# A change to a kernel

A Trainium2 kernel in raw Bass. Each change is traced through the code before it is run; then its result is given, and at the end why.

## The inputs

From the reference program:

~~~python
D_MODEL = 2048
BATCH = 1
SEQ = 512
DEPTH = 1
D_MIX = D_MODEL
WIDTH_A = D_MIX // 2
WIDTH_B = D_MIX - WIDTH_A
CHUNK = 128
HEADS_A = 8
DH_A = WIDTH_A // HEADS_A
HEADS_B = 16
DH_B = WIDTH_B // HEADS_B
Q_BLOCK = 128
EPS = 1e-6
SPLIT_SIZES = (WIDTH_A, WIDTH_A, WIDTH_A, WIDTH_B, WIDTH_B, WIDTH_B, WIDTH_B, HEADS_B)
D_IN = sum(SPLIT_SIZES)
DEPTH_2 = 2
GRID_W = 64
CTX_LEN = 256
GLA_HEADS = 4
GLA_DK = 256
GLA_DV = 256
GLA_KEY_W = GLA_HEADS * GLA_DK
GLA_VAL_W = GLA_HEADS * GLA_DV
GLA_GATE_RANK = 16
GLA_TAU = 16.0
GLA_CHUNK = 64
CONV_W = D_MODEL // 2
CONV_K = 3
POOL_W = D_MODEL
POOL_WINDOWS = (2, 4, 8, 16)
POOL_GROUP = POOL_W // len(POOL_WINDOWS)
E_SIZES = (GLA_KEY_W, GLA_VAL_W, GLA_GATE_RANK, GLA_GATE_RANK, GLA_KEY_W, GLA_VAL_W,
           CONV_W, CONV_W, CONV_W, CONV_W)
E_IN = sum(E_SIZES)
E_STATE_COLS = GLA_KEY_W + GLA_VAL_W + 2 * GLA_GATE_RANK
E_MIX = GLA_VAL_W + CONV_W
O_IN = 2 * POOL_W
LN_EPS = 1e-5
_drawn_inputs = setup_inputs
def setup_inputs(seed=0):
    out = dict(first_inputs(seed))
    for name, value in second_inputs(seed + 1).items():
        if name != "x":
            out[name + "_2"] = value
    return out
def setup_inputs(seed=0):
    import zlib
    import numpy as np
    out = dict(_drawn_inputs(seed))
    spreads = {}
    factors = {'b_ada': 4.917,
     'ln_v_b': 8.0,
     'ctx_2': 8.0,
     'c_ctx_2': 8.0,
     'b_ada_2': 6.424,
     'w_gate_f_2': 8.0,
     'b_gate_f_2': 8.0,
     'w_gate_b_2': 8.0,
     'b_gate_b_2': 8.0,
     'gla_norm_w_2': 47.913,
     'pool_scale_2': 46.305}
    for name, (base, spread) in spreads.items():
        noise = np.random.default_rng([zlib.crc32(name.encode()), seed]).standard_normal(out[name].shape)
        drawn = base * np.exp(spread * noise) if base else spread * noise
        out[name] = jnp.asarray(drawn.astype(out[name].dtype))
    for name, factor in factors.items():
        out[name] = (out[name] * factor).astype(out[name].dtype)
    return out
~~~

## The kernel

This version passes the check below. Parts that the changes do not touch are left out, as marked.

~~~python
import numpy as np
import concourse.bass as bass
from concourse import mybir
P = 128
D = 2048
S = 512
SC = 256
KT = D // P
GC = 512
NT = S // P
NTC = SC // P
EPS, LN_EPS = 1e-6, 1e-5
ALPHA = float(np.float32(4.0 ** 0.25))
TAU = 16.0
HEADS_A, HEADS_B, DH_B = 8, 16, 64
# ... lines 16 to 18 left out
RING = 4
RAW = 4
NEG = -1.0e30
B1, E_IN = "w_in", "w_in_e_2"
def plan():
    g = []
    def add(name, w, col, n, mode, operand, kt=KT, tile0=0, tok=S, width=GC):
# ... lines 26 to 49 left out
    for i in range(4):
        g.append(dict(name="pool", i=i, n=4, w=f"w_pool_2.{i}", col=0, width=GC, mode="T", operand=6,
                      kt=4, tile0=4 * i, tok=S, part=None))
    add("wo3", "w_out_o_2", 0, 4, "T", 7)
    first = {}
    kc = 0
    for n, x in enumerate(g):
        x["kc"] = kc
# ... lines 58 to 69 stand in the diff
N_START = 8
VEC = {}
_at = 0
# ... lines 73 to 76 left out
NVEC = _at
T_ENTER, T_LOGIT, T_DIAGONAL = 1, 4, 3
T_LEVEL = [2 if n % 3 == 2 and n < 12 else 1 for n in range(2 * len(LEVELS))]
# ... lines 80 to 92 stand in the diff
AT_RT, AT_WG, AT_VE, AT_ST, AT_VH, AT_G, AT_E, AT_M, AT_AM, AT_R, AT_QB = (
    2048, 2560, 3072, 7168, 8192, 9216, 10240, 11264, 13312, 15360, 15872)
AT_CONV, CONV_SLOTS = 3072, 7
# ... lines 96 to 98 left out
class Build:
    def __init__(self, nc, A, out):
# ... lines 101 to 106 left out
        self.Y = sb("Y", [P, KT, S])
        self.w_raw = sb("w_raw", [P, RAW, 2, GC])
        self.w_hi = sb("w_hi", [P, RING, GC], f32r)
        self.w_lo = sb("w_lo", [P, RING, GC], f32r)
# ... lines 111 to 117 left out
        self.small = sb("small", [P, 96])
        self.arena = sb("arena", [P, ARENA])
        self.ps = nc.alloc_psum_tensor("ps", [P, 8, GC], f32)
        c = self.const
        self.ident, self.ones = c[:, 0:P], c[:, P:2 * P]
# ... lines 123 to 127 left out
        self.f_sp = nc.dram_tensor("f_spill", (HEADS_B, S), f32, kind="Internal").ap()
        self.s_sp = nc.dram_tensor("state_spill", (P, GLA_HEADS, 4 * DK), f32, kind="Internal").ap()
        self.c_sp = nc.dram_tensor("conv_spill", (P, 2 * GLA_HEADS, 4 * S), f32, kind="Internal").ap()
        self.sems = {}
        self.bank_free = [self.sem("even_banks_free"), self.sem("odd_banks_free")]
        self.w_in = [self.sem(f"weights_in_{i}") for i in range(RAW)]
        self.a_in = [self.sem(f"modulation_in_{i}") for i in range(2)]
        self.start_in = [self.sem(f"start_in_{i}") for i in range(8)]
    def at(self, word, *shape):
        n = 1
        for k in shape:
            n *= k
        assert word + n <= ARENA, (word, shape)
        v = self.arena[:, word:word + n]
        if len(shape) == 2:
            v = v.rearrange("p (a b) -> p a b", a=shape[0])
        if len(shape) == 3:
            v = v.rearrange("p (a b c) -> p a b c", a=shape[0], b=shape[1])
        return v
    def sem(self, name):
        if name not in self.sems:
            self.sems[name] = self.nc.alloc_semaphore(name)
        return self.sems[name]
    def weight(self, g):
        name, _, part = g["w"].partition(".")
        w = self.A[name]
        w = w[0, int(part)] if part else w[0]
        return w.rearrange("(k p) n -> p k n", p=P)
def ordinal(n):
    return sum(x["part"] is not None for x in GROUPS[:n])
# ... lines 158 to 160 left out
def tmp_uses(n):
    return sum(x["name"] in TMP_USERS for x in GROUPS[:n])
def sync_program(B, sp):
    A, sem, at = B.A, B.sem, B.at
    rows = B.Y[:, 15, :].rearrange("p (r c) -> p r c", c=P)
# ... lines 166 to 194 left out
    for n in range(64):
        pair, kt = divmod(n, KT)
# ... lines 197 to 210 left out
    def weights(n, m, r=0):
        g = GROUPS[n]
        slot = (g["kc"] // 2 + m) % RAW
        if g["kc"] + 2 * m >= 2 * RAW:
            sp.wait_ge(sem("lo_done"), r * 8 + (g["kc"] + 2 * m - 2 * RAW + 2))
        tiles = slice(2 * m, 2 * m + 2) if isinstance(r, int) else bass.ds(r * 8 + 2 * m, 2)
        sp.dma_start(B.w_raw[:, slot, :, 0:g["width"]],
                     B.weight(g)[:, tiles, g["col"]:g["col"] + g["width"]]).then_inc(B.w_in[slot], 16)
    def modulation(n, m):
        part, o = GROUPS[n]["part"], ordinal(n)
# ... lines 221 to 230 left out
        before = n and GROUPS[n - 1]["part"] is not None
# ... lines 232 to 248 left out
    def residual(n):
        i = GROUPS[n]["i"]
        if i == 0:
            if GROUPS[n]["name"] == "wo2":
                sp.wait_ge(sem("conv_done"), 8)
            sp.wait_ge(sem("spilled"), 16 * (1 + ("wo1", "wo2", "wo3").index(GROUPS[n]["name"])))
            sp.wait_ge(B.bank_free[(n - 1) % 2], (n - 1) // 2 + 1)
# ... lines 256 to 270 stand in the diff
        sp.dma_start(B.s_sp.rearrange("p h w -> p (h w)"), at(AT_STO, 1, 4096)[:, 0, :]).then_inc(sem("states_spilled"), 16)
    def head_loads(i):
        at_int = isinstance(i, int)
        gate_weights(B, sp, at(AT_WG, 2, DK), slice(0, DK) if at_int else bass.ds(i * DK, DK), sem("head_in"))
        sp.dma_start(at(AT_ST, 1, 4 * DK)[:, 0, :], B.s_sp[:, i, :] if at_int else
                     B.s_sp[:, bass.ds(i, 1), :].rearrange("p o w -> p (o w)")).then_inc(sem("head_in"), 16)
    def beside_store(k, i):
        sp.wait_ge(sem("beside_left"), i * 8 + (4 * k + 8))
        rows = B.c_sp[:, 2 * i + k, :] if isinstance(i, int) else \
            B.c_sp[:, bass.ds(i * 2 + k, 1), :].rearrange("p o w -> p (o w)")
        sp.dma_start(rows, B.a_raw[:, :, :, :].rearrange("p a b c -> p (a b c)")).then_inc(sem("beside_stored"), 16)
    def head_turn(i):
        g = GROUPS[FIRST["beside"]]
        for m in range(KT):
            slot = (g["kc"] // 2 + m) % RAW
            sp.wait_ge(sem("lo_done"), i * 32 + (g["kc"] + 2 * m - 2 * RAW + 2))
            col = g["col"] + m // 8 * GC
# ... lines 288 to 302 left out
    def conv_loads(i, m):
# ... lines 304 to 308 left out
        if 0 <= j < 8:
            if j >= CONV_SLOTS:
                sp.wait_ge(sem("conv_done"), j - CONV_SLOTS + 1)
# ... lines 312 to 318 stand in the diff
    sp.dma_start(at(AT_BS, 1, HEADS_A * P)[:, 0, :],
                 A["b_s"].rearrange("o h t -> o (h t)").to_broadcast([P, HEADS_A * P])).then_inc(sem("bs_in"), 16)
    names = [x["name"] for x in GROUPS]
    for n, name in enumerate(names):
        g = GROUPS[n]
        if name == "beside":
            if g["i"] == 0:
# ... lines 326 to 331 stand in the diff
            for r, v in enumerate(("ln_v_g", "ln_v_b")):
                sp.dma_start(at(TMP, 2, 1024)[:, r, :], A[v].to_broadcast([P, 1024])).then_inc(sem("ln_rows_in"), 16)
        stream(n, middles.get(n))
        if name == "q" and g["i"] == 0:
            sp.wait_ge(sem("f_summed"), 1)
            sp.dma_start(B.f_sp, B.arena[96:112, AT_F:AT_F + S]).then_inc(sem("f_spilled"), 16)
            sp.wait_ge(sem("f_spilled"), 16)
            for b in range(NT):
                sp.dma_start(at(AT_FQ, NT, HEADS_B)[:, b, :],
                             B.f_sp[:, b * P:(b + 1) * P].rearrange("h p -> p h")).then_inc(sem("f_cols_in"), 16)
# ... lines 342 to 359 left out
def start_step(n):
    pair, kt = divmod(n, KT)
    return 34 * pair + 2 + 2 * (kt + 1)
def pool_program(B, pool):
    nc, sem, at = B.nc, B.sem, B.at
# ... lines 365 to 377 left out
def scalar_program(B, act):
    nc, sem, at, ps, Y = B.nc, B.sem, B.at, B.ps, B.Y
    ACT = mybir.ActivationFunctionType
    f32 = mybir.dt.float32
    Act = nc.scalar.activation
# ... lines 383 to 387 left out
            act.wait_ge(sem("w_used"), c - RING + 1)
        Act(B.w_hi[:, c % RING, 0:width], B.w_raw[:, raw, c % 2, 0:width], ACT.Copy).then_inc(sem("hi_done"), 1)
    def ahead(n):
        c, k, width = GROUPS[n]["kc"], GROUPS[n]["kt"], GROUPS[n]["width"]
        after = GROUPS[n + 1]["width"] if n + 1 < len(GROUPS) else 0
        if k == KT and after == width:
            with act.Fori(0, 2) as r:
                for t in range(c + 4, c + 12):
                    raw = t // 2 % RAW
                    if t % 2 == 0:
                        act.wait_ge(B.w_in[raw], r * 16 + 16 * (t // (2 * RAW) + 1))
                    act.wait_ge(sem("w_used"), r * 8 + (t - RING + 1))
                    Act(B.w_hi[:, t % RING, 0:width], B.w_raw[:, raw, t % 2, 0:width],
                        ACT.Copy).then_inc(sem("hi_done"), 1)
        else:
            for t in range(c + 4, c + k):
                high_tile(t, width)
            if after:
                for t in range(c + k, c + k + 4):
                    high_tile(t, after)
    def conv_ahead(n):
        for t in range(KT):
            high_tile(GROUPS[n]["kc"] + 4 + t, GC)
            for j in range(8):
                if CONV_AT[j] == (GROUPS[n]["i"], t):
                    act.wait_ge(sem(f"conv_in_{j}"), 16)
                    x = at(AT_CONV, CONV_SLOTS, 4, S)[:, j % CONV_SLOTS, 3, :]
                    Act(x, x, ACT.Silu).then_inc(sem("conv_gate"), 1)
# ... lines 416 to 418 left out
            act.wait_ge(sem("w_used"), last)
# ... lines 420 to 426 left out
    def from_y(operand, first=0, tiles=KT):
# ... lines 428 to 461 left out
    Act(B.vec[:, 0:48], B.vec[:, 0:48], ACT.Silu).then_inc(sem("vec_ready"), 1)
    for t in range(KT):
        act.wait_ge(sem("turned"), t + 1)
        Act(Y[:, t, :], ps[:, 1 + t % 4, :], ACT.Copy).then_inc(sem("x_turned"), 1)
    norm(0)
    from_mod(0)
    for s in range(4):
        high_tile(s, GC)
    for n, g in enumerate(GROUPS):
        name, i = g["name"], g["i"]
        if name == "beside":
# ... lines 473 to 478 stand in the diff
            ahead(n)
        bank = 4 * (n % 2)
        free = B.bank_free[n % 2]
        if name not in DVE_EVAC:
            act.wait_ge(sem("w_used"), g["kc"] + g["kt"])
        banks = ps[:, bank:bank + 4, :]
        if name == "va":
            Act(at(AT_VA, NT, 1024)[:, :, i * GC:(i + 1) * GC], banks, ACT.Gelu).then_inc(free, 1)
            if i == 1:
                act.wait_ge(sem("value_variance"), 1)
                Act(B.small[:, 0:4], B.small[:, 0:4], ACT.Sqrt).then_inc(sem("value_deviation"), 1)
        if name == "f":
# ... lines 491 to 493 left out
            Act(f, ps[96:112, bank, :], ACT.Identity, bias=B.bf[96:112, :]).then_inc(free, 1)
# ... lines 495 to 500 left out
        if name == "q":
            Act(Y[:, 8 + 4 * i:12 + 4 * i, :], banks, ACT.Copy, scale=DH_B ** -0.5).then_inc(free, 1)
        if name == "k":
            Act(at(AT_K, 8, S)[:, 4 * i:4 * i + 4, :], banks, ACT.Copy).then_inc(free, 1)
        if name == "v":
            Act(at(AT_V, NT, 1024)[:, :, i * GC:(i + 1) * GC], banks, ACT.Copy).then_inc(free, 1)
            if i == 1:
# ... lines 508 to 518 stand in the diff
            from_y(1)
        if name == "wo1" and i == 3:
            from_mod(2, SC)
        if name == "cr":
            Act(B.arena[0:32, AT_RC:AT_RC + SC], ps[0:32, bank, 0:SC], ACT.Copy).then_inc(free, 1)
            norm(1)
        if name == "ck":
            Act(at(AT_KC, NTC, 1024)[:, :, i * GC:(i + 1) * GC], ps[:, bank:bank + 2, :], ACT.Copy).then_inc(free, 1)
        if name == "cv":
            Act(at(AT_VC, NTC, 1024)[:, :, i * GC:(i + 1) * GC], ps[:, bank:bank + 2, :], ACT.Copy).then_inc(free, 1)
# ... lines 529 to 555 left out
    for t in range(NT):
        for j in range(4):
# ... lines 558 to 561 left out
            Act(at(AT_OUT, 2, D)[:, t % 2, j * GC:(j + 1) * GC], ps[:, k % 4, :], ACT.Copy).then_inc(sem("out_taken"), 1)
        nc.scalar.drain().then_inc(sem("out_rows"), 1)
CONV_AT = [(0, 9), (0, 12), (0, 15), (1, 1), (1, 4), (1, 7), (1, 10), (1, 13)]
# ... lines 565 to 596 stand in the diff
    Act = nc.scalar.activation
    tc = at(AT_TC, 8, GC)
# ... lines 599 to 601 left out
    Act(tc, tc, ACT.Exp, scale=-1.0)
    nc.scalar.drain()
    Act(tc, tc, ACT.Ln, bias=1.0).then_inc(sem("ctx_log"), 1)
# ... lines 605 to 608 left out
    Act(at(AT_STO, 8, GC), ps[:, :, :], ACT.Copy).then_inc(sem("states_out"), 1)
def gla_scalar(B, act):
    nc, sem, at, ps, Y = B.nc, B.sem, B.at, B.ps, B.Y
    ACT = mybir.ActivationFunctionType
    Act = nc.scalar.activation
# ... lines 614 to 616 left out
    first = FIRST["beside"]
    kc = GROUPS[first]["kc"]
# ... lines 619 to 622 left out
    with act.Fori(0, GLA_HEADS) as i:
        made = 4
        def high_to(tiles):
            nonlocal made
            while made < tiles:
                c = kc + made
                if c % 2 == 0:
                    act.wait_ge(B.w_in[c // 2 % RAW], i * 64 + 16 * (c // (2 * RAW) + 1))
                act.wait_ge(sem("w_used"), i * 32 + (c - RING + 1))
                Act(B.w_hi[:, c % RING, :], B.w_raw[:, c // 2 % RAW, c % 2, :], ACT.Copy).then_inc(sem("hi_done"), 1)
                made += 1
        def leave(k):
            act.wait_ge(sem("w_used"), i * 32 + (kc + KT * (k + 1)))
# ... lines 636 to 648 left out
        Act(tmp, tmp, ACT.Exp, scale=-1.0)
        high_to(6)
        nc.scalar.drain()
        Act(tmp, tmp, ACT.Ln, bias=1.0).then_inc(sem("g_log"), 1)
# ... lines 653 to 689 left out
def tensor_program(B, pe):
    nc, sem, at, ps, Y = B.nc, B.sem, B.at, B.ps, B.Y
    f32 = mybir.dt.float32
    mm = nc.tensor.matmul
    def turn(out, src, rows=P):
# ... lines 695 to 701 left out
    def tile_products(g, n, slot, t, taken=None, left=None):
        bank = 4 * (n % 2)
        k = g["tile0"] + t
        first, last_t = t == 0, t == g["kt"] - 1
        hi, lo = B.w_hi[:, slot, :], B.w_lo[:, slot, :]
        if g["mode"] == "T":
            w, tok = g["width"], g["tok"]
            for j in range((w + P - 1) // P):
                m = min(P, w - j * P)
                if left:
                    left(j)
                if j == 3 and taken is not None:
                    pe.wait_ge(sem("part_taken"), taken)
                dst = ps[0:m, bank + j, 0:tok]
                cols = slice(j * P, j * P + m)
                mm(dst, hi[:, cols], B.op_hi[:, k, 0:tok], start=first, stop=False)
                mm(dst, hi[:, cols], B.op_lo[:, k, 0:tok], start=False, stop=False)
                last = mm(dst, lo[:, cols], B.op_hi[:, k, 0:tok], start=False, stop=last_t)
        else:
            for j in range(g["tok"] // P):
                if j == 3 and taken is not None:
                    pe.wait_ge(sem("part_taken"), taken)
                dst = ps[:, bank + j, :]
                rows = slice(j * P, j * P + P)
                mm(dst, B.op_hi[:, k, rows], hi, start=first, stop=False)
                mm(dst, B.op_lo[:, k, rows], hi, start=False, stop=False)
                last = mm(dst, B.op_hi[:, k, rows], lo, start=False, stop=last_t)
        return last
# ... lines 730 to 738 left out
            pe.wait_ge(sem("lo_done"), c(g["kc"] + t + 1, 32))
            pe.wait_ge(sem("op_tile"), KT * g["operand"] + g["tile0"] + t + 1)
            tile_products(g, n, (g["kc"] + t) % RING, t, taken if t == 0 else None).then_inc(sem("w_used"), 1)
# ... lines 742 to 761 left out
    rows = Y[:, 15, :].rearrange("p (r c) -> p r c", c=P)
# ... lines 763 to 766 left out
        last = turn(ps[:, 0, r * P:r * P + k], rows[0:k, r, :], k)
# ... lines 768 to 778 left out
        last = turn(ps[:, 5 + h // 4, h % 4 * P:(h % 4 + 1) * P], at(AT_WS_RAW, HEADS_A, P)[:, h, :])
# ... lines 780 to 784 left out
    def run(first, pairs):
        beside = lambda n: [GROUPS[k]["part"] is not None for k in (n - 2, n - 1, n)]
        assert all(beside(first + 2 * k) == beside(first) for k in range(pairs))
        if pairs == 1:
            group(first)
            group(first + 1)
        else:
            with pe.Fori(0, pairs) as r:
                group(first, r)
                group(first + 1, r)
    F = FIRST
    run(F["va"], 1)
    group(F["f"])
# ... lines 798 to 804 stand in the diff
    c_tok = at(AT_CTOK, NTC, D)
    for n in range(F["cr"] - 2, F["cr"]):
        pe.wait_ge(B.bank_free[n % 2], n // 2 + 1)
# ... lines 808 to 822 left out
    run(F["ev"], 1)
    gla_tensor(B, pe, tile_products)
    run(F["egb"], 1)
    run(F["wo2"], 1)
    run(F["wo2"] + 2, 1)
    norm_sums(2)
# ... lines 829 to 835 stand in the diff
    norm_sums(3)
    norm_squares(3)
    for t in range(NT):
# ... lines 839 to 846 left out
def mixer_tensor(B, pe):
    nc, sem, at, ps, Y = B.nc, B.sem, B.at, B.ps, B.Y
    mm = nc.tensor.matmul
    for n in (FIRST["v"], FIRST["v"] + 1):
        pe.wait_ge(B.bank_free[n % 2], n // 2 + 1)
    pe.wait_ge(sem("part_taken"), ordinal(FIRST["v"] + 1))
    pe.wait_ge(sem("value_normed"), 1)
    pe.wait_ge(sem("ws_masked"), 1)
    for h in range(HEADS_A):
        for b in range(NT):
            last = mm(ps[:, h, b * P:(b + 1) * P], at(AT_VA, NT, 1024)[:, b, h * P:(h + 1) * P],
                      at(AT_WST, HEADS_A, P)[:, h, :], start=True, stop=True)
        last.then_inc(sem("mixing"), 1)
    pe.wait_ge(sem("mixed"), HEADS_A)
# ... lines 861 to 901 stand in the diff
    for n in (FIRST["cv"], FIRST["cv"] + 1):
        pe.wait_ge(B.bank_free[n % 2], n // 2 + 1)
    pe.wait_ge(sem("ctx_gates_in"), 64)
    pe.wait_ge(sem("normed"), 8)
    r_c, wg = at(AT_RC, SC), at(AT_WGC, 2, 1024)
    for d in range(2):
        for t in range(NTC):
            for c in range(2):
                last = mm(ps[:, 4 * d + 2 * t + c, :], r_c[0:33, t * P:(t + 1) * P], wg[0:33, d, c * GC:(c + 1) * GC],
# ... lines 911 to 914 left out
    for d in range(2):
        for t in range(NTC):
            for c in range(2):
                bank = 4 * d + 2 * t + c
# ... lines 919 to 924 left out
    keys, vc = at(AT_TC, 2, 2, 1024), at(AT_VC, NTC, 1024)
# ... lines 926 to 933 left out
def gla_tensor(B, pe, tile_products):
    nc, sem, at, ps = B.nc, B.sem, B.at, B.ps
    mm = nc.tensor.matmul
# ... lines 937 to 942 left out
    pe.wait_ge(sem("part_taken"), ordinal(FIRST["ev"] + 1))
    kc = GROUPS[FIRST["beside"]]["kc"]
    with pe.Fori(0, GLA_HEADS) as i:
        used = 0
        def tiles(count):
            nonlocal used
            for _ in range(count):
                k, t = divmod(used, KT)
                g = GROUPS[FIRST["beside"] + k]
                pe.wait_ge(sem("lo_done"), i * 32 + (kc + used + 1))
                def left(bank):
                    pe.wait_ge(sem("beside_left"), i * 8 + (4 * k + bank + 1))
                tile_products(g, 0, (kc + used) % RING, t, left=left if t == 0 else None).then_inc(sem("w_used"), 1)
# ... lines 956 to 1020 left out
def vector_program(B, dve):
    nc, sem, at, ps, Y = B.nc, B.sem, B.at, B.ps, B.Y
    ALU, AX = mybir.AluOpType, mybir.AxisListType
    f32 = mybir.dt.float32
    V = nc.vector
    def low_tile(c, width):
        dve.wait_ge(sem("hi_done"), c + 1)
        if c >= RING:
            dve.wait_ge(sem("w_used"), c - RING + 1)
        V.tensor_tensor(B.w_lo[:, c % RING, 0:width], B.w_raw[:, c // 2 % RAW, c % 2, 0:width],
                        B.w_hi[:, c % RING, 0:width].bitcast(f32), ALU.subtract).then_inc(sem("lo_done"), 1)
    def part_tile(n, t, r=0):
        part, o = GROUPS[n]["part"], ordinal(n)
# ... lines 1034 to 1037 left out
        for v, first in enumerate(vectors):
            col = B.vec[:, first + t:first + t + 1] if isinstance(r, int) else B.vec[:, bass.ds(r * 8 + (first + t), 1)]
            sums = B.acc[:, o % 2, v, :]
            last = V.scalar_tensor_tensor(out=sums, in0=B.a_raw[:, t // 2 % 2, t % 2, :], scalar=col, in1=sums,
                                          op0=ALU.mult, op1=ALU.add)
        last.then_inc(sem("part_tile"), 1)
    def ahead(n):
        g = GROUPS[n]
        c, k, width, part = g["kc"], g["kt"], g["width"], g["part"]
        after = GROUPS[n + 1]["width"] if n + 1 < len(GROUPS) else 0
# ... lines 1048 to 1054 stand in the diff
                    dve.wait_ge(sem("hi_done"), r * 8 + (x + 1))
                    dve.wait_ge(sem("w_used"), r * 8 + (x - RING + 1))
                    V.tensor_tensor(B.w_lo[:, x % RING, 0:width], B.w_raw[:, x // 2 % RAW, x % 2, 0:width],
                                    B.w_hi[:, x % RING, 0:width].bitcast(f32), ALU.subtract).then_inc(sem("lo_done"), 1)
                    if part is not None:
                        part_tile(n, t, r)
        else:
            for t in range(max(k, 4)):
                if t < k - 4:
                    low_tile(c + 4 + t, width)
                elif after:
# ... lines 1066 to 1079 stand in the diff
        x = at(AT_CONV, CONV_SLOTS, 4, S)[:, j % CONV_SLOTS, :, :]
        u, v = (x[:, k, :].rearrange("p (r w) -> p r w", w=GRID_W) for k in (1, 2))
        tap = [B.vec[:, VEC["conv"] + 8 * k + j:VEC["conv"] + 8 * k + j + 1] for k in range(3)]
        V.tensor_tensor(x[:, 1, :], x[:, 1, :], x[:, 2, :], ALU.mult)
        V.tensor_tensor(x[:, 0, :], x[:, 0, :], x[:, 3, :], ALU.mult)
        V.drain()
        V.tensor_scalar(v, u, tap[1], None, ALU.mult)
        V.drain()
        V.scalar_tensor_tensor(out=v[:, :, 1:], in0=u[:, :, :-1], scalar=tap[0], in1=v[:, :, 1:],
                               op0=ALU.mult, op1=ALU.add)
        V.drain()
        V.scalar_tensor_tensor(out=v[:, :, :-1], in0=u[:, :, 1:], scalar=tap[2], in1=v[:, :, :-1],
                               op0=ALU.mult, op1=ALU.add)
        V.drain()
        V.tensor_tensor(Y[:, 8 + j, :], x[:, 2, :], x[:, 0, :], ALU.mult).then_inc(sem("conv_done"), 1)
# ... lines 1095 to 1099 left out
        V.drain().then_inc(sem("part_taken"), 1)
# ... lines 1101 to 1113 left out
            dve.wait_ge(sem("w_used"), last_use(operand - 1))
# ... lines 1115 to 1132 left out
        dve.wait_ge(sem("w_used"), last_use(operand - 1))
# ... lines 1134 to 1157 left out
    for pair in range(4):
# ... lines 1159 to 1183 left out
    V.tensor_tensor(at(AT_WST, HEADS_A, P), ps[:, 5:7, :].rearrange("p b (h t) -> p (b h) t", t=P),
                    B.tri_le.unsqueeze(1).to_broadcast([P, HEADS_A, P]), ALU.mult).then_inc(sem("ws_masked"), 1)
# ... lines 1186 to 1193 left out
    for c in range(4):
        low_tile(c, GC)
    for n, g in enumerate(GROUPS):
        name, i = g["name"], g["i"]
        if name == "beside":
# ... lines 1199 to 1208 stand in the diff
        if name in DVE_EVAC:
            dve.wait_ge(sem("w_used"), g["kc"] + g["kt"])
            V.drain()
        if name == "va" and i == 1:
            for k in range(2):
                dve.wait_ge(B.bank_free[(n - 1 + k) % 2], (n - 1 + k) // 2 + 1)
            va = at(AT_VA, NT, 1024)
# ... lines 1216 to 1229 left out
            rows = at(TMP, 2, 1024)
# ... lines 1231 to 1238 left out
        if name == "f":
# ... lines 1240 to 1246 left out
            V.tensor_scalar(f, B.arena[96:112, AT_FQ:AT_FQ + S], -1.0, None, ALU.mult).then_inc(sem("f_summed"), 1)
        if name == "v" and i == 1:
            dve.wait_ge(sem("bs_in"), 16)
            for h in range(HEADS_A):
                dve.wait_ge(sem("mixing"), h + 1)
                V.tensor_tensor(Y[:, h, :].rearrange("p (b t) -> p b t", t=P),
# ... lines 1253 to 1263 stand in the diff
            if name == "gb" and i == 1:
                split_y(1)
            if name == "egb" and i == 1:
                split_y(4)
        if name in ("wo1", "wo2", "wo3"):
# ... lines 1269 to 1299 left out
        if name == "pool":
            if i == 0:
                m = FIRST["gt"] + 3
                for k in (m - 1, m):
                    dve.wait_ge(B.bank_free[k % 2], k // 2 + 1)
            for t in range(4):
                f = 4 * i + t
                last = V.scalar_tensor_tensor(out=Y[:, f, :], in0=ps[:, bank + t, :],
                                              scalar=B.vec[:, VEC["pool_s"] + f:VEC["pool_s"] + f + 1],
                                              in1=at(AT_GATE, KT, S)[:, f, :], op0=ALU.mult, op1=ALU.mult)
# ... lines 1310 to 1335 stand in the diff
                V.tensor_tensor(diag, diag, B.causal, ALU.add)
                V.drain()
# ... lines 1338 to 1352 stand in the diff
    V = nc.vector
    dve.wait_ge(sem("ctx_log"), 1)
    tc, la, kc = at(AT_TC, 8, GC), at(AT_LAC, 8, GC), at(AT_KC, NTC, 1024)
    for b in range(0, 8, 4):
        V.scalar_tensor_tensor(out=la[:, b:b + 4, :], in0=ps[:, b:b + 4, :], scalar=0.0, in1=tc[:, b:b + 4, :],
                               op0=ALU.min, op1=ALU.subtract)
    V.drain().then_inc(sem("ctx_gates"), 1)
    dve.wait_ge(sem("ctx_decays"), 1)
    for n in (FIRST["ck"], FIRST["ck"] + 1):
        dve.wait_ge(B.bank_free[n % 2], n // 2 + 1)
# ... lines 1363 to 1366 left out
def gla_vector(B, dve):
    nc, sem, at, ps, Y = B.nc, B.sem, B.at, B.ps, B.Y
    ALU = mybir.AluOpType
    V = nc.vector
# ... lines 1371 to 1377 left out
    kc = GROUPS[FIRST["beside"]]["kc"]
    dve.sem_inc(sem("heads_done"), 1)
    with dve.Fori(0, GLA_HEADS) as i:
        made = 4
        def low_to(tiles):
            nonlocal made
            while made < tiles:
                c = kc + made
                dve.wait_ge(sem("hi_done"), i * 32 + (c + 1))
                dve.wait_ge(sem("w_used"), i * 32 + (c - RING + 1))
                V.tensor_tensor(B.w_lo[:, c % RING, :], B.w_raw[:, c // 2 % RAW, c % 2, :],
                                B.w_hi[:, c % RING, :].bitcast(mybir.dt.float32), ALU.subtract)\
                    .then_inc(sem("lo_done"), 1)
                made += 1
# ... lines 1392 to 1394 left out
        V.scalar_tensor_tensor(out=tmp, in0=ps[:, 4:8, :], scalar=0.0, in1=tmp, op0=ALU.min, op1=ALU.subtract)
# ... lines 1396 to 1423 left out
            dve.sem_inc(sem("vector_passed"), 1)
# ... lines 1425 to 1474 left out
        R = at(AT_R, S)
# ... lines 1476 to 1485 left out
def pool_vector(B, dve, i, banks, free):
    nc, sem, at, Y = B.nc, B.sem, B.at, B.Y
    ALU = mybir.AluOpType
    V = nc.vector
# ... lines 1490 to 1509 left out
        last = V.scalar_tensor_tensor(out=out[:, :, r, :], in0=out[:, :, r, :], scalar=1.0 / (b - a),
                                      in1=g[:, :, r, :], op0=ALU.mult, op1=ALU.subtract)
    last.then_inc(sem("pooled"), 1)
def model_kernel(nc, A, out):
    B = Build(nc, A, out)
# ... lines 1515 to 1531 left out
def constants():
    i = np.arange(P)
    row, col = i[:, None], i[None, :]
# ... lines 1535 to 1540 left out
    for h in LEVELS:
        pair = (row // (2 * h) == col // (2 * h)) & (row // h != col // h)
# ... lines 1543 to 1561 left out
~~~

## The check

Each version is built for the chip and then run in the instruction-level simulator with its race detector on. The run must end, and the outputs must be finite and agree with the reference within bounds. A version can fail by a data race, a semaphore race, a deadlock, NaN or inf, wrong values, a read of memory that it has not written, or a refusal by the build. The simulator fills memory that was never written with NaN and refuses most reads of bytes that still belong to an earlier tile.

## Change 1, to the kernel above

~~~diff
--- before.py
+++ after.py
@@ -58,12 +58,11 @@
         kc += x["kt"]
         first.setdefault(x["name"], n)
     total = kc
-    n0, n1, n2 = first["va"], first["r"], first["wo2"]
-    for j in range(16):
-        g[n0 + j]["part"] = 8 + j
-    for j in range(6):
-        g[n1 + j]["part"] = 24 + j
-        g[n2 + j]["part"] = 30 + j
+    part = 8
+    for start, count in ((first["va"], 8), (first["gb"], 5), (first["r"], 6), (first["egb"] + 1, 9)):
+        for j in range(count):
+            g[start + j]["part"] = part
+            part += 1
     return g, first, total
 GROUPS, FIRST, CHUNKS = plan()
 DVE_EVAC = ("wo1", "wo2", "wo3", "xp", "pool")
@@ -80,13 +79,15 @@
 T_CROSS, T_TAKEN, T_OUT = 4, 1, 1
 T_HEAD = T_ENTER + T_LOGIT + T_DIAGONAL
 assert T_HEAD + sum(T_LEVEL) + T_CROSS + T_TAKEN + T_OUT == 2 * KT
+def attention_first(k):
+    return FIRST[("ua", "ga")[k]]
 def level_tiles(n):
     return T_HEAD + sum(T_LEVEL[:n + 1]) if n >= 0 else T_HEAD + n + 1
 N_CONST = 7 * P + S
 TMP = 0
 AT_X_TOK, AT_START, AT_WS_RAW = 0, 8192, 16384
 AT_VA, AT_K, AT_V, AT_WST, AT_BS, AT_F, AT_FQ = 2048, 6144, 10240, 14336, 15360, 16384, 16896
-AT_NEGF, AT_LOGIT, AT_PT, AT_OTOK, AT_KST, AT_QST = 2048, 3072, 4096, 5120, 5632, 0
+AT_NEGF, AT_LOGIT, AT_PT, AT_OTOK, AT_QST, AT_KST = 2048, 3072, 4096, 5120, 14336, 15360
 AT_XRES, AT_SQ, AT_RSTD = 2048, 4096, 8192
 AT_CTOK, AT_KC, AT_VC, AT_RC, AT_WGC = 8704, 8704, 10752, 12800, 13056
 AT_LAC, AT_TC, AT_STO = 0, 4096, 13056
@@ -256,15 +257,22 @@
         else:
             sp.wait_ge(B.bank_free[(n - 1) % 2], (n - 1) // 2 + 1)
         sp.dma_start(at(AT_XRES, 4, S), B.x_sp[:, 4 * i:4 * i + 4, :]).then_inc(sem("residual_in"), 16)
-    def attention_loads():
-        sp.wait_ge(sem("mixed"), HEADS_A)
-        for h in range(2):
-            sp.dma_start(at(AT_NEGF, 2, S)[:, h, :], B.f_sp[h:h + 1, :].to_broadcast([P, S])).then_inc(B.sem(f"f_row_in_{h}"), 16)
-        with sp.Fori(1, HEADS_B // 2) as i:
-            for h in range(2):
-                sp.wait_ge(sem("logits"), i * 8 + (4 * h - 4))
-                sp.dma_start(at(AT_NEGF, 2, S)[:, h, :],
-                             B.f_sp[bass.ds(i * 2 + h, 1), :].to_broadcast([P, S])).then_inc(B.sem(f"f_row_in_{h}"), 16)
+    def attention_turn(r, k):
+        g = GROUPS[attention_first(k)]
+        def f_row(q, h):
+            sp.wait_ge(sem("logits"), r * 16 + (32 * k + 8 * q + 4 * h + 4))
+            sp.dma_start(at(AT_NEGF, 2, S)[:, h, :],
+                         B.f_sp[bass.ds(r * 4 + (8 * k + 2 * q + h), 1), :].to_broadcast([P, S]))\
+                .then_inc(B.sem(f"f_row_in_{h}"), 16)
+        for m in range(KT // 2):
+            slot = (g["kc"] // 2 + m) % RAW
+            sp.wait_ge(sem("lo_done"), r * 16 + (g["kc"] + 2 * m - 2 * RAW + 2))
+            sp.dma_start(B.w_raw[:, slot, :, :],
+                         B.weight(g)[:, 2 * m:2 * m + 2, bass.ds(r * GC + g["col"], GC)]).then_inc(B.w_in[slot], 16)
+            if m in (2, 4):
+                f_row(0, m // 2 - 1)
+            if m in (6, 7):
+                f_row(1, m - 6)
     def state_stores():
         spill_stream(1)
         sp.wait_ge(sem("states_out"), 1)
@@ -312,7 +320,7 @@
             src = B.c_sp.rearrange("p (v h) (t s) -> p v (h t) s", v=4, t=4)
             sp.dma_start(at(AT_CONV, CONV_SLOTS, 4, S)[:, j % CONV_SLOTS, :, :], src[:, :, j, :])\
                 .then_inc(B.sem(f"conv_in_{j}"), 16)
-    middles = {FIRST["ua"]: attention_loads, FIRST["r"]: state_stores,
+    middles = {FIRST["r"]: state_stores,
                FIRST["xp"]: lambda: spill_stream(2)}
     sp.wait_ge(sem("masks_made"), 1)
     sp.wait_ge(sem("acc_step"), start_step(63))
@@ -326,6 +334,11 @@
                 head_turn(0)
                 with sp.Fori(1, GLA_HEADS) as i:
                     head_turn(i)
+            continue
+        if name in ("ua", "ga"):
+            if g["i"] == 0:
+                with sp.Fori(0, 2) as r:
+                    attention_turn(r, name == "ga")
             continue
         if name == "va" and g["i"] == 1:
             sp.wait_ge(sem("op_tile"), KT)
@@ -473,6 +486,10 @@
             if i == 0:
                 gla_scalar(B, act)
             continue
+        if name in ("ua", "ga"):
+            if i == 0:
+                attention_scalar(B, act, name == "ga")
+            continue
         if name == "egb":
             conv_ahead(n)
         else:
@@ -508,11 +525,9 @@
                 nc.scalar.drain()
                 act.wait_ge(sem("value_normed"), 1)
                 act.wait_ge(sem("mixing"), HEADS_A)
-                attention_scalar(B, act)
         if name in TMP_USERS:
-            if tmp_uses(n):
-                act.wait_ge(sem("tmp_free"), tmp_uses(n))
-            Act(at(TMP, 4, S), banks, ACT.Gelu if name == "ua" else ACT.Silu).then_inc(sem("tmp_full"), 1)
+            act.wait_ge(sem("tmp_free"), tmp_uses(n) + 1)
+            Act(at(TMP, 4, S), banks, ACT.Silu).then_inc(sem("tmp_full"), 1)
             nc.scalar.drain().then_inc(free, 1)
         if name == "gb" and i == 1:
             act.wait_ge(sem("mixer_out"), 1)
@@ -565,32 +580,58 @@
 MOD_OPERANDS = {0: 0, 2: 16, 3: 32, 5: 48}
 def modulated(operand):
     return MOD_OPERANDS[operand]
-def attention_scalar(B, act):
+def attention_scalar(B, act, k):
     nc, sem, at, ps, Y = B.nc, B.sem, B.at, B.ps, B.Y
     ACT = mybir.ActivationFunctionType
     Act = nc.scalar.activation
     logit, p_t = at(AT_LOGIT, 2, S), at(AT_PT, 2, S)
-    act.sem_inc(sem("p_taken"), 2)
-    act.sem_inc(sem("o_taken"), 1)
-    with act.Fori(0, HEADS_B // 2) as i:
-        act.wait_ge(sem("scores"), i * 8 + 1)
+    kc = GROUPS[attention_first(k)]["kc"]
+    if not k:
+        act.sem_inc(sem("p_taken"), 1)
+        act.sem_inc(sem("gate_left"), 4)
+    with act.Fori(0, 2) as i:
+        made = 4
+        def high_to(tiles):
+            nonlocal made
+            while made < tiles:
+                c = kc + made
+                if c % 2 == 0:
+                    act.wait_ge(B.w_in[c // 2 % RAW], i * 32 + 16 * (c // (2 * RAW) + 1))
+                act.wait_ge(sem("w_used"), i * 16 + (c - RING + 1))
+                Act(B.w_hi[:, c % RING, :], B.w_raw[:, c // 2 % RAW, c % 2, :], ACT.Copy).then_inc(sem("hi_done"), 1)
+                made += 1
+        act.wait_ge(sem("scores"), i * 16 + (32 * k + 1))
         act.sem_inc(sem("scalar_passed"), 1)
-        Act(at(AT_QST, 1, S), Y[:, bass.ds(i + 8, 1), :], ACT.Copy).then_inc(sem("staged"), 1)
-        Act(at(AT_KST, 1, S), at(AT_K, 8, S)[:, bass.ds(i, 1), :], ACT.Copy).then_inc(sem("staged"), 1)
-        for u in range(9):
-            if u < 8:
+        Act(at(AT_QST, 2, S), Y[:, bass.ds(i * 2 + (4 * k + 8), 2), :], ACT.Copy).then_inc(sem("staged"), 1)
+        Act(at(AT_KST, 2, S), at(AT_K, 8, S)[:, bass.ds(i * 2 + 4 * k, 2), :], ACT.Copy).then_inc(sem("staged"), 1)
+        for u in range(17):
+            if u < 16:
                 w = P * (u % 4 + 1)
-                act.wait_ge(sem("logits"), i * 8 + u + 1)
+                act.wait_ge(sem("logits"), i * 16 + (32 * k + u + 9))
                 Act(logit[:, u % 2, 0:w], logit[:, u % 2, 0:w], ACT.Exp, bias=B.small[:, 8 + u % 2:9 + u % 2],
                     accum_out=B.small[:, 16 + u:17 + u]).then_inc(sem("probs"), 1)
+            if u == 11:
+                pair_out(B, act, i, k, 0)
             if u >= 1:
                 w = P * ((u - 1) % 4 + 1)
-                act.wait_ge(sem("p_turned"), i * 8 + u + 2)
-                act.wait_ge(sem("pv"), i * 8 + u)
-                Act(p_t[:, (u - 1) % 2, 0:w], ps[:, 2 + (u - 1) % 2, 0:w], ACT.Copy).then_inc(sem("p_taken"), 1)
-        act.wait_ge(sem("o_turned"), i + 2)
-        act.sem_inc(sem("scalar_passed"), 1)
-        Act(Y[:, bass.ds(i + 8, 1), :], ps[:, 6:7, :], ACT.Copy).then_inc(sem("o_taken"), 1)
+                act.wait_ge(sem("p_turned"), i * 16 + (32 * k + u + 2))
+                act.wait_ge(sem("pv"), i * 16 + (32 * k + u))
+                Act(p_t[:, (u - 1) % 2, 0:w], ps[:, 6, 0:w], ACT.Copy).then_inc(sem("p_taken"), 1)
+            high_to(u + 3)
+        high_to(20)
+        pair_out(B, act, i, k, 1)
+        act.wait_ge(sem("w_used"), i * 16 + (kc + KT))
+        act.wait_ge(sem("tmp_free"), i + (2 * k + 1))
+        for b in range(4):
+            Act(at(TMP, 4, S)[:, b, :], ps[:, b, :], ACT.Silu if k else ACT.Gelu).then_inc(sem("gate_left"), 1)
+        nc.scalar.drain().then_inc(sem("tmp_full"), 1)
+    for n in range(2):
+        nc.scalar.drain().then_inc(B.bank_free[n], 1)
+def pair_out(B, act, i, k, q):
+    act.wait_ge(B.sem("o_turned"), i * 2 + (4 * k + q + 3))
+    act.sem_inc(B.sem("scalar_passed"), 1)
+    B.nc.scalar.activation(B.Y[:, bass.ds(i * 2 + (4 * k + q + 8), 1), :], B.ps[:, 6:7, :],
+                           mybir.ActivationFunctionType.Copy).then_inc(B.sem("o_taken"), 1)
 def context_scalar(B, act):
     nc, sem, at, ps = B.nc, B.sem, B.at, B.ps
     ACT = mybir.ActivationFunctionType
@@ -798,7 +839,9 @@
     run(F["q"], 2)
     run(F["v"], 1)
     mixer_tensor(B, pe)
-    run(F["ua"], 3)
+    attention_tensor(B, pe, 0, tile_products)
+    attention_tensor(B, pe, 1, tile_products)
+    run(F["gb"], 1)
     run(F["wo1"], 1)
     run(F["wo1"] + 2, 1)
     pe.wait_ge(sem("ctx_in"), 16)
@@ -829,7 +872,8 @@
     norm_squares(2)
     run(F["xp"], 1)
     run(F["xp"] + 2, 1)
-    run(F["xp"] + 4, 2)
+    run(F["gt"], 1)
+    run(F["gt"] + 2, 1)
     for i in range(4):
         group(F["pool"] + i)
     run(F["wo3"], 2)
@@ -861,41 +905,57 @@
     pe.sem_inc(sem("scores"), 1)
     pe.sem_inc(sem("pv"), 2)
     pe.sem_inc(sem("p_turned"), 2)
-    pe.sem_inc(sem("o_turned"), 1)
-    q, k, v = at(AT_QST, S), at(AT_KST, S), at(AT_V, NT, 1024)
-    logit, p_t, o_tok = at(AT_LOGIT, 2, S), at(AT_PT, 2, S), at(AT_OTOK, NT, P)
-    with pe.Fori(0, HEADS_B // 2) as i:
-        pe.wait_ge(sem("staged"), i * 2 + 2)
-        for s in range(10):
-            if s < 8:
-                half, b = s // 4, s % 4
+    pe.sem_inc(sem("o_turned"), 2)
+def attention_tensor(B, pe, k, tile_products):
+    nc, sem, at, ps = B.nc, B.sem, B.at, B.ps
+    mm = nc.tensor.matmul
+    queries, keys, v = at(AT_QST, 2, S), at(AT_KST, 2, S), at(AT_V, NT, 1024)
+    logit, p_t, o_tok = at(AT_LOGIT, 2, S), at(AT_PT, 2, S), at(AT_OTOK, 2, NT, P)
+    g = GROUPS[attention_first(k)]
+    with pe.Fori(0, 2) as i:
+        def tile(t):
+            pe.wait_ge(sem("lo_done"), i * 16 + (g["kc"] + t + 1))
+            def left(bank):
+                pe.wait_ge(sem("gate_left"), i * 4 + (8 * k + bank + 1))
+            tile_products(g, 0, (g["kc"] + t) % RING, t, left=left if t == 0 else None).then_inc(sem("w_used"), 1)
+        def turn_outputs(q):
+            pe.wait_ge(sem("o_scaled"), i * 16 + (32 * k + 8 * q + 10))
+            for b in range(NT):
+                last = nc.tensor.transpose(ps[:, 6, b * P:(b + 1) * P], o_tok[:, q, b, :], B.ident)
+            last.then_inc(sem("o_turned"), 1)
+        pe.wait_ge(sem("staged"), i * 2 + (4 * k + 2))
+        for s in range(18):
+            if s < 16:
+                pair, half, b = s // 8, s // 4 % 2, s % 4
                 rows = slice(DH_B * half, DH_B * (half + 1))
-                pe.wait_ge(sem("score_slots"), i * 8 + s + 1)
-                last = mm(ps[:, s % 2, 0:P * (b + 1)], q[rows, b * P:(b + 1) * P], k[rows, 0:P * (b + 1)],
-                          start=True, stop=True)
-                last.then_inc(sem("scores"), 1)
-            if 1 <= s < 9:
-                u = s - 1
-                pe.wait_ge(sem("probs"), i * 8 + u + 1)
-                pe.wait_ge(sem("p_taken"), i * 8 + u + 1)
-                for c in range(u % 4 + 1):
-                    last = nc.tensor.transpose(ps[:, 2 + u % 2, c * P:(c + 1) * P], logit[:, u % 2, c * P:(c + 1) * P],
-                                               B.ident)
-                last.then_inc(sem("p_turned"), 1)
+                pe.wait_ge(sem("score_slots"), i * 16 + (32 * k + s + 1))
+                mm(ps[:, 4 + s % 2, 0:P * (b + 1)], queries[rows, pair, b * P:(b + 1) * P],
+                   keys[rows, pair, 0:P * (b + 1)], start=True, stop=True).then_inc(sem("scores"), 1)
             if s >= 2:
                 u = s - 2
-                pe.wait_ge(sem("p_taken"), i * 8 + u + 3)
-                pe.wait_ge(sem("o_scaled"), i * 8 + u + 1)
+                pe.wait_ge(sem("p_taken"), i * 16 + (32 * k + u + 2))
+                pe.wait_ge(sem("o_scaled"), i * 16 + (32 * k + u + 1))
                 for c in range(u % 4 + 1):
-                    last = mm(ps[:, 4 + u % 2, 0:DH_B], p_t[:, u % 2, c * P:(c + 1) * P],
-                              v[:, c, bass.ds(i * P + DH_B * (u // 4), DH_B)], start=c == 0, stop=c == u % 4)
+                    last = mm(ps[:, 7, DH_B * (u % 2):DH_B * (u % 2 + 1)], p_t[:, u % 2, c * P:(c + 1) * P],
+                              v[:, c, bass.ds(i * 2 * P + (P * (4 * k + u // 8) + DH_B * (u // 4 % 2)), DH_B)],
+                              start=c == 0, stop=c == u % 4)
                 last.then_inc(sem("pv"), 1)
-        pe.wait_ge(sem("o_scaled"), i * 8 + 10)
-        pe.wait_ge(sem("o_taken"), i + 1)
-        for b in range(NT):
-            last = nc.tensor.transpose(ps[:, 6, b * P:(b + 1) * P], o_tok[:, b, :], B.ident)
-        last.then_inc(sem("o_turned"), 1)
-    pe.wait_ge(sem("o_taken"), HEADS_B // 2 + 1)
+            if s == 11:
+                turn_outputs(0)
+                tile(s)
+            if 1 <= s < 17:
+                u = s - 1
+                pe.wait_ge(sem("probs"), i * 16 + (32 * k + u + 1))
+                pe.wait_ge(sem("p_taken"), i * 16 + (32 * k + u + 1))
+                if s == 11:
+                    pe.wait_ge(sem("o_taken"), i * 2 + (4 * k + 1))
+                for c in range(u % 4 + 1):
+                    last = nc.tensor.transpose(ps[:, 6, c * P:(c + 1) * P], logit[:, u % 2, c * P:(c + 1) * P], B.ident)
+                last.then_inc(sem("p_turned"), 1)
+            if s < 16 and s != 11:
+                tile(s)
+        turn_outputs(1)
+        pe.wait_ge(sem("o_taken"), i * 2 + (4 * k + 2))
 def context_tensor(B, pe):
     nc, sem, at, ps = B.nc, B.sem, B.at, B.ps
     mm = nc.tensor.matmul
@@ -1048,7 +1108,7 @@
         if part is not None:
             V.memset(B.acc[:, ordinal(n) % 2, :, :], 0.0)
             V.drain()
-        if k == KT and after == width and n > 0:
+        if k == KT and after == width and n > 0 and g["name"] != "egb":
             with dve.Fori(0, 2) as r:
                 for t in range(8):
                     x = c + 4 + t
@@ -1066,14 +1126,11 @@
                     low_tile(c + 4 + t, after)
                 if part is not None:
                     part_tile(n, t)
+                for j in range(8):
+                    if g["name"] == "egb" and CONV_AT[j] == (g["i"], t):
+                        conv_tile(j)
         if n and GROUPS[n - 1]["part"] is not None:
             take_part(GROUPS[n - 1]["part"], ps[:, 4 * ((n + 1) % 2) + 3, :], ordinal(n))
-    def conv_ahead(n):
-        for t in range(KT):
-            low_tile(GROUPS[n]["kc"] + 4 + t, GC)
-            for j in range(8):
-                if CONV_AT[j] == (GROUPS[n]["i"], t):
-                    conv_tile(j)
     def conv_tile(j):
         dve.wait_ge(sem(f"conv_in_{j}"), 16)
         dve.wait_ge(sem("conv_gate"), j + 1)
@@ -1199,10 +1256,11 @@
             if i == 0:
                 gla_vector(B, dve)
             continue
-        if name == "egb":
-            conv_ahead(n)
-        else:
-            ahead(n)
+        if name in ("ua", "ga"):
+            if i == 0:
+                attention_vector(B, dve, name == "ga")
+            continue
+        ahead(n)
         bank = 4 * (n % 2)
         free = B.bank_free[n % 2]
         banks = ps[:, bank:bank + 4, :]
@@ -1253,11 +1311,12 @@
                                 ps[:, h, :].rearrange("p (b t) -> p b t", t=P),
                                 at(AT_BS, HEADS_A, P)[:, h:h + 1, :].to_broadcast([P, NT, P]), ALU.add)\
                     .then_inc(sem("mixed"), 1)
-            attention_vector(B, dve)
+            V.drain().then_inc(sem("logits"), 8)
+            V.drain().then_inc(sem("tmp_free"), 1)
         if name in TMP_USERS:
             dve.wait_ge(sem("tmp_full"), tmp_uses(n) + 1)
             if name == "gb" and i == 0:
-                dve.wait_ge(sem("o_taken"), HEADS_B // 2 + 1)
+                dve.wait_ge(sem("o_taken"), HEADS_B // 2)
             t = 4 * i + (8 if name == "gb" else 0)
             V.drain()
             V.tensor_tensor(Y[:, t:t + 4, :], Y[:, t:t + 4, :], at(TMP, 4, S), ALU.mult).then_inc(sem("tmp_free"), 1)
@@ -1310,26 +1369,40 @@
             last.then_inc(free, 1)
             if i == 3:
                 split_y(7)
-def attention_vector(B, dve):
-    nc, sem, at, ps = B.nc, B.sem, B.at, B.ps
+def attention_vector(B, dve, k):
+    nc, sem, at, ps, Y = B.nc, B.sem, B.at, B.ps, B.Y
     ALU, AX = mybir.AluOpType, mybir.AxisListType
     V = nc.vector
-    logit, neg_f, f_col, o_tok = at(AT_LOGIT, 2, S), at(AT_NEGF, 2, S), at(AT_FQ, NT, HEADS_B), at(AT_OTOK, NT, P)
-    dve.wait_ge(sem("f_cols_in"), 64)
-    dve.sem_inc(sem("score_slots"), 2)
-    dve.sem_inc(sem("o_scaled"), 2)
-    with dve.Fori(0, HEADS_B // 2) as i:
-        for u in range(10):
-            if u < 8:
+    logit, neg_f, f_col, o_tok = at(AT_LOGIT, 2, S), at(AT_NEGF, 2, S), at(AT_FQ, NT, HEADS_B), at(AT_OTOK, 2, NT, P)
+    kc = GROUPS[attention_first(k)]["kc"]
+    if not k:
+        dve.wait_ge(sem("f_cols_in"), 64)
+        dve.sem_inc(sem("score_slots"), 2)
+        dve.sem_inc(sem("o_scaled"), 2)
+    with dve.Fori(0, 2) as i:
+        made = 4
+        def low_to(tiles):
+            nonlocal made
+            while made < tiles:
+                c = kc + made
+                dve.wait_ge(sem("hi_done"), i * 16 + (c + 1))
+                dve.wait_ge(sem("w_used"), i * 16 + (c - RING + 1))
+                V.tensor_tensor(B.w_lo[:, c % RING, :], B.w_raw[:, c // 2 % RAW, c % 2, :],
+                                B.w_hi[:, c % RING, :].bitcast(mybir.dt.float32), ALU.subtract)\
+                    .then_inc(sem("lo_done"), 1)
+                made += 1
+        for u in range(18):
+            if u < 16:
                 h, b = u // 4, u % 4
                 w = P * (b + 1)
                 if b == 0:
-                    dve.wait_ge(B.sem(f"f_row_in_{h}"), i * 16 + 16)
-                dve.wait_ge(sem("scores"), i * 8 + u + 2)
-                dve.wait_ge(sem("p_turned"), i * 8 + u + 1)
+                    dve.wait_ge(B.sem(f"f_row_in_{h % 2}"), i * 32 + (64 * k + 16 * (h // 2 + 1)))
+                dve.wait_ge(sem("scores"), i * 16 + (32 * k + u + 2))
+                dve.wait_ge(sem("p_turned"), i * 16 + (32 * k + u + 1))
                 L = logit[:, u % 2, 0:w]
-                V.scalar_tensor_tensor(out=L, in0=neg_f[:, h, 0:w], scalar=f_col[:, b, bass.ds(i * 2 + h, 1)],
-                                       in1=ps[:, u % 2, 0:w], op0=ALU.subtract, op1=ALU.add)\
+                V.scalar_tensor_tensor(out=L, in0=neg_f[:, h % 2, 0:w],
+                                       scalar=f_col[:, b, bass.ds(i * 4 + (8 * k + h), 1)],
+                                       in1=ps[:, 4 + u % 2, 0:w], op0=ALU.subtract, op1=ALU.add)\
                     .then_inc(sem("score_slots"), 1)
                 V.drain()
                 diag = logit[:, u % 2, w - P:w]
@@ -1338,15 +1411,21 @@
                 V.tensor_reduce(B.small[:, 8 + u % 2:9 + u % 2], L, AX.X, ALU.max, negate=True)\
                     .then_inc(sem("logits"), 1)
             if u >= 2:
-                k = u - 2
-                dve.wait_ge(sem("probs"), i * 8 + k + 1)
-                V.reciprocal(B.small[:, 24 + k:25 + k], B.small[:, 16 + k:17 + k])
+                o = u - 2
+                dve.wait_ge(sem("probs"), i * 16 + (32 * k + o + 1))
+                V.reciprocal(B.small[:, 32 + o:33 + o], B.small[:, 16 + o:17 + o])
                 V.drain()
-                dve.wait_ge(sem("pv"), i * 8 + k + 3)
-                if k == 0:
-                    dve.wait_ge(sem("o_turned"), i + 1)
-                V.tensor_scalar(o_tok[:, k % 4, DH_B * (k // 4):DH_B * (k // 4 + 1)], ps[:, 4 + k % 2, 0:DH_B],
-                                B.small[:, 24 + k:25 + k], None, ALU.mult).then_inc(sem("o_scaled"), 1)
+                dve.wait_ge(sem("pv"), i * 16 + (32 * k + o + 3))
+                if o % 8 == 0:
+                    dve.wait_ge(sem("o_turned"), i * 2 + (4 * k + o // 8 + 1))
+                V.tensor_scalar(o_tok[:, o // 8, o % 4, DH_B * (o // 4 % 2):DH_B * (o // 4 % 2 + 1)],
+                                ps[:, 7, DH_B * (o % 2):DH_B * (o % 2 + 1)],
+                                B.small[:, 32 + o:33 + o], None, ALU.mult).then_inc(sem("o_scaled"), 1)
+            low_to(u + 3)
+        dve.wait_ge(sem("tmp_full"), i + (2 * k + 1))
+        V.drain()
+        V.tensor_tensor(Y[:, bass.ds(i * 4, 4), :], Y[:, bass.ds(i * 4, 4), :], at(TMP, 4, S), ALU.mult)
+        V.drain().then_inc(sem("tmp_free"), 1)
 def context_vector(B, dve):
     nc, sem, at, ps = B.nc, B.sem, B.at, B.ps
     ALU = mybir.AluOpType
~~~

### Trace

1. Hunks in order.
- `plan`: parts 8..35 move to va..v0, gb0..wo1_2, r (6 groups) and egb1..xp3.
- Constants: `attention_first`; `AT_QST` 14336, `AT_KST` 15360.
- SP: `attention_turn` streams the ua/ga weights and f rows.
- ACT: dispatch of ua/ga; `tmp_free` thresholds; a new `attention_scalar` and `pair_out` (banks 0-3 and 6, `gate_left`).
- PE: `attention_tensor` puts scores in banks 4/5, turns in bank 6, pv in two halves of bank 7, gate products in banks 0-3; gt runs split.
- DVE: `conv_ahead` folded into `ahead`; a new `attention_vector` with `small` 32..47 and a doubled `AT_OTOK`.

2. Arena space. `AT_OTOK` is 5120 + 2·4·128 = 6144, exactly where `AT_K` begins. `AT_QST` covers 14336..15359 and `AT_KST` 15360..16383, ending at `AT_F`. They replace WST and BS. Their last readers precede staging: PE waits `mixed` 8 before its first `scores` increment, and ACT stages after `scores` ≥ 1. Closed.

3. Restaging at i=1, k=0. ACT waits `scores` ≥ 17, which is the initial 1 plus 16 scores, so every score matmul on the old queries is done. PE waits `staged` ≥ 4. Each side matches.

4. f rows. `logits` starts at 8. For r=0, row (q=1,h=0) waits 12, so four logits of head 0 are done before row 0 is replaced. (1,1) waits 16. At r=1, (0,0) waits 20, after head 2, and (0,1) waits 24, after head 3. DVE thresholds at h=2 are 32 on `f_row_in_0`, and at i=1,h=0 48: the third load. Could SP block weights? (1,0) at m=6 needs u=3, while m=7 carries tiles 14 and 15, wanted near u=12. At r=1, m=4's f row needs u=15 of the previous trip, and only m=0,1 are needed for tiles 16..19. No cycle.

5. Weights. ACT and DVE reach tile u+3 after step u and tile 20 at the end. PE `tile(s)` needs `lo_done` kc+s+1, available after DVE step s-2, and u=0,1 need no new tile. Slot reuse at c waits `w_used` c-3. The next trip begins with four tiles ready, as `made = 4` assumes.

6. Bank 6. `p_taken` starts at 1, so turn u waits for the copy of u-1. At s=11 the pv of 9 first waits `p_taken` ≥ 11, meaning copies 0..9 are done, and then `turn_outputs(0)` writes. ACT runs `pair_out` before copy 10, and PE waits `o_taken` ≥ 1 before turning 10. One bank has one owner at a time. DVE logits 11 needs `p_turned` 12, i.e. turns 0..9, already issued. No deadlock there.

7. `o_scaled` starts at 2; `turn_outputs(0)` waits 10, which is eight scalings, and q=1 waits 18. DVE at i=1,o=0 waits `o_turned` ≥ 3 (initial 2 plus one). That protects `o_tok`.

8. Gate banks. `gate_left` starts at 4; bank b at i=1 waits 4+b+1, the b-th ACT read. At k=1 it waits 8+b+1, and 4+8=12 are present. `tmp_free`: one from v1, then one per trip; gb0 waits 5. `bank_free` gains one per parity per k, matching two groups.

9. Bank 7. PE writes `ps[:, 7, DH_B * (u % 2):DH_B * (u % 2 + 1)]`; formerly it was bank `4 + u % 2`. The wait before pv u is `o_scaled` ≥ u+1 (i=k=0). With initial 2 this guarantees scalings 0..u-2 only. Can DVE still read bank 7 for o=u-1 while PE writes u?

10. Search for another edge. pv u also waits `p_taken` ≥ u+2, the copy of u. ACT makes that copy at its step u+1, after `logits` for u+1. DVE increments `logits` for u+1 before its `if u >= 2:` block, where it scales o=u-1. So scaling u-1 comes after the last DVE increment PE inherits. `tile(u+1)` waits `lo_done` kc+u+2, from DVE step u-1, whose scaling is u-3. `score_slots` reaches only logits u. No edge orders the read of u-1 before the write of u.

11. Last trip: u=15. PE at s=17 waits `o_scaled` ≥ 16, i.e. 14 scalings (0..13), and `p_taken` ≥ 17. ACT's copy 15 at its step 16 has no exp before it. DVE may still be in `low_to(18)` before scaling 14. No gate tile stands between turn 15 and pv 15 on PE. The two can meet in the same bank and all four quadrants. The Trainium skill's PSUM page says that a TensorE write and a VectorE read in one bank × quadrant collide even at disjoint columns. Separate 64-column halves do not close it. Accumulation itself is safe: start clears only bits, and group u-1 has already ended.

12. Modulation parts. Eight from va is 8..15, gb 16..20, r 21..26, egb1=27, wo2_0..3=28..31, xp 32..35: 28 in all. Mixer waits `ordinal(FIRST["v"] + 1)` = 8, matching take-up in v1's `ahead`.

13. Part 31 is taken at the end of `ahead(xp0)`, whose low tiles wait for xp0's products through tile 15. Formerly 31 rode on wo2_1. If xp's operand needs parts 24..31, as the startup's eight parts suggest, its last tiles depend on part 31, giving a cycle or a stale read. The mapping and the waits of `from_mod` are left out, so this stays a suspicion, later in time than step 9.

14. conv in `ahead`: egb takes the static path with k=16; t<12 makes c+4+t, and t≥12 makes the next group's tiles, the same numbers as before. The conv test sits inside t. The pairs for gt avoid the `beside` assertion, since xp3 has a part and gt1 does not.

15. Weighing. The sharing of bank 7 by pv u and scaling u-1 has no ordering edge in the printed lines and arises in the attention, before the doubtful part 31. Whether it is reported depends on bank-level checking or on timing, and the gate tile often separates the two. The likeliest first failure is a PSUM bank conflict on bank 7.

Verdict before the run: it fails with a data race (chance of passing: 38 in 100).

### Result

The version failed with a data race.

~~~text
PsumBankConflict: PSUM bank conflict (core 0): PE WRITE(ps) and the earlier DVE READ(ps) both use PSUM bank 7, partitions 0-31, and nothing orders them: the earlier instruction is DVE instruction #581 and engine PE is only synchronized with DVE instructions through #579.
Prior Instruction I-8021 : DVE TensorScalarPtr wait:S[o_turned]>=R[DVE_tmp_8018] out=[dt.float32@arena_set+5120:[[17408, 128], [1, 64]]] in=[dt.float32@ps_set+3584:[[4096, 128], [1, 64]], dt.float32@small_set+32:[[96, 128], [1, 1]]] op0=AluOpType.mult reverse0=False op1=AluOpType.bypass reverse1=False apply_transpose=False is_tensor_scalar_addr=False is_scalar_tensor_tensor=False is_tensor_tensor_scan=False negate_second_output=False  update:S[o_scaled]++1
Current Instruction I-16216 :  PE Matmult wait:S[o_scaled]>=R[PE_tmp_16154] out=[dt.float32@ps_set+3648:[[4096, 128], [1, 64]]] in=[dt.float32@arena_set:R[PE_tmp_16188][[17408, 128], [1, 64]], dt.float32@arena_set+4608:[[17408, 128], [1, 128]]] start_tensor_calc=True stop_tensor_calc=False tile_size=(128, 128) tile_position=(0, 0) 
~~~

## Trying a fix

Steps 9 and 10 found it. DVE #581, the read at ps 3584 with `small` column 32, is scaling 0; the PE write at 3648 from arena 4608 is pv 1. PE knows DVE only through #579. The pv wait must count scaling u-1, hence one higher.

~~~diff
--- before.py
+++ after.py
@@ -935,5 +935,5 @@
                 u = s - 2
                 pe.wait_ge(sem("p_taken"), i * 16 + (32 * k + u + 2))
-                pe.wait_ge(sem("o_scaled"), i * 16 + (32 * k + u + 1))
+                pe.wait_ge(sem("o_scaled"), i * 16 + (32 * k + u + 2))
                 for c in range(u % 4 + 1):
                     last = mm(ps[:, 7, DH_B * (u % 2):DH_B * (u % 2 + 1)], p_t[:, u % 2, c * P:(c + 1) * P],
~~~

With the initial 2, the new count covers scalings 0 to u-1, so no read of bank 7 is open when pv u writes. Scaling u-1 needs pv u-1, exp u-1 and DVE logits u+1, whose scores and turns PE issues before pv u, so no cycle appears. At i=1, u=0 the count is 18, already reached. The larger doubt is part 31 of step 13: xp0 likely needs it before `ahead` takes it, and that fault could now show. Chance of passing: 45 in 100.

The patched version read memory that it had not written, or went out of bounds.

~~~text
RuntimeError: Attempt to read data for sbuf tensor mod (id: 17) accessed memory that's uninitialized
~~~

### A second try, on top of the first

The run shows the first fault gone: the bank conflict is no longer reported, and a second fault that it hid now shows. `mod` is read before it is written; the message names no instruction. Step 13 suspected part 31. `plan` gives parts 28 to 31 to wo2_0 to wo2_3, and `ahead` takes a group's part only at the end of the next group's call. So part 31 is taken at the end of `ahead` for xp0, after xp0's low tiles, while operand 5 likely needs parts 24 to 31 before xp0. Up to wo2_2 there are 8 + 5 + 6 + 4 = 23 slots for the 24 parts 8 to 31. A repair must supply one earlier slot. The group before r, likely cv1, leaves `a_raw` free of the beside stores, and its part is taken in r.

~~~diff
--- before.py
+++ after.py
@@ -60,5 +60,5 @@
     total = kc
     part = 8
-    for start, count in ((first["va"], 8), (first["gb"], 5), (first["r"], 6), (first["egb"] + 1, 9)):
+    for start, count in ((first["va"], 8), (first["gb"], 5), (first["r"] - 1, 7), (first["egb"] + 1, 8)):
         for j in range(count):
             g[start + j]["part"] = part
~~~

The counts 8 + 5 + 7 + 8 still make 28 parts. Part 31 moves to wo2_2 and is taken in `ahead` for wo2_3, before the last residual is finished; the gates 32 to 35 end at xp2, well before wo3. A part before a narrow group already occurs at va1 and f. The risk lies in left-out lines: the sum of the new part falls after the context work and must find its bank free, and a rolled PE loop over ck and cv might miss it. Chance of passing: 57 in 100.

The patched version passed the check.

The pass bears out both edits: the first run removed the bank conflict, the last the unwritten read of `mod`. The patched version was not run on a chip. It cures the faults. The first edit gives up the overlap of pv u with scaling u-1. Moving that scaling before logits u+1 on DVE would not replace the higher count, because pv 15 has no logits 16 through which PE could learn of scaling 14. That operand 5 needs part 31, that cv1 precedes r, and which parts are gates were guesses at left-out lines.

## Why change 1 failed

Ownership in PSUM goes by bank and 32-partition quadrant, not by columns; this comes from the message and from the PSUM page of the Trainium skill. Before the change, neighbouring pv results went to `ps[:, 4 + u % 2, 0:DH_B]`, so the scaling still open read another bank and the wait for u+1 was enough.

The second fault has its own rule: every part of a modulation vector has to be taken before the operand built from it is made. `ahead` takes a part one group after the group that carries it, so the last carrier has to stand at least two groups before the first consumer. Before the change, the later parts began in wo2 with 30, so 31 rode on its second group and was taken in the third.

On hardware the result could be wrong whenever the pv write and the scaling overlap: the page gives mostly wrong read data and error 1004. Not run there.

The trace in hindsight. The forecast of a data race was right. Steps 9 and 10 decided it, and they hold. Step 11 looked at the last turn, u=15; the reported pair is u=1 with o=0, so the gap is present from the start. The closing remark that the gate tile often separates the two is a guess; the check wants an ordering edge.

Step 13 rested on left-out lines and was called a suspicion. The runs bear it out: with the bank conflict gone, `mod` was read unwritten, which is the stale read rather than the cycle. In the patched version part 31 rides on the third wo2 group, is taken in `ahead` of the fourth, and the check passes.

To carry over. When results that alternated between two PSUM banks are folded into column halves of one bank, recount every wait before the TensorE write: it must cover the other engine's read of the immediately preceding result, since disjoint columns give no protection. When work is spread over other groups, also count the slots up to the first consumer, with the delay between carrying a part and taking it.
